# A change to a kernel

A Trainium2 kernel in raw Bass. Each change is traced through the code before it is run; then its result is given, and at the end why.

## The inputs

From the reference program:

~~~python
D_MODEL = 1024
BATCH = 1
SEQ = 512
DEPTH = 2
HEAD_DIM = 64
SWA_Q_HEADS = 8
SWA_KV_HEADS = 2
SWA_GROUP = SWA_Q_HEADS // SWA_KV_HEADS
SWA_WINDOW = 128
MOBA_HEADS = 8
MOBA_BLOCK = 256
MOBA_TOPK = 3
MOBA_Q_CHUNK = 128
HGRN_HEADS = 8
HGRN_DK = D_MODEL // HGRN_HEADS
HGRN_DV = D_MODEL // HGRN_HEADS
HGRN_WIDTH = HGRN_HEADS * HGRN_DK
HGRN_CHUNK = 64
D_FF = 2816
N_EVEN = (DEPTH + 1) // 2
N_ODD = DEPTH // 2
DEEPNORM_ALPHA = (2 * DEPTH) ** 0.25
DEEPNORM_BETA = (8 * DEPTH) ** -0.25
FFN_RES_WEIGHT = 0.5
LN_EPS = 1e-5
RMS_EPS = 1e-6
ATTN_SCALE = HEAD_DIM ** -0.5
SWA_Q_W = SWA_Q_HEADS * HEAD_DIM
SWA_KV_W = SWA_KV_HEADS * HEAD_DIM
MOBA_W = MOBA_HEADS * HEAD_DIM
EVEN_SPLITS = (SWA_Q_W, SWA_Q_W + SWA_KV_W, SWA_Q_W + 2 * SWA_KV_W,
               SWA_Q_W + 2 * SWA_KV_W + MOBA_W, SWA_Q_W + 2 * SWA_KV_W + 2 * MOBA_W)
EVEN_IN_WIDTH = SWA_Q_W + 2 * SWA_KV_W + 3 * MOBA_W
EVEN_OUT_WIDTH = SWA_Q_W + MOBA_W
_drawn_inputs = setup_inputs
def setup_inputs(seed: int = 0) -> dict:
    key = jax.random.key(seed)
    ks = jax.random.split(key, 13)
    f32 = jnp.float32
    def nrm(k, shape, scale):
        return jax.random.normal(k, shape, f32) * scale
    return {
        "x": nrm(ks[0], (BATCH, SEQ, D_MODEL), 1.0),
        "ffn_w1": nrm(ks[1], (DEPTH, 2, D_MODEL, D_FF), D_MODEL ** -0.5),
        "ffn_w3": nrm(ks[2], (DEPTH, 2, D_MODEL, D_FF), D_MODEL ** -0.5),
        "ffn_w2": nrm(ks[3], (DEPTH, 2, D_FF, D_MODEL), D_FF ** -0.5 * DEEPNORM_BETA),
        "ln_g": 1.0 + nrm(ks[4], (DEPTH, 3, D_MODEL), 0.02),
        "ln_b": nrm(ks[5], (DEPTH, 3, D_MODEL), 0.02),
        "attn_w_in": nrm(ks[6], (N_EVEN, D_MODEL, EVEN_IN_WIDTH), D_MODEL ** -0.5),
        "attn_sinks": nrm(ks[7], (N_EVEN, SWA_Q_HEADS), 1.0),
        "attn_w_out": nrm(ks[8], (N_EVEN, EVEN_OUT_WIDTH, D_MODEL), EVEN_OUT_WIDTH ** -0.5 * DEEPNORM_BETA),
        "hgrn_w_in": nrm(ks[9], (N_ODD, D_MODEL, 4 * HGRN_WIDTH), D_MODEL ** -0.5),
        "hgrn_norm_g": 1.0 + nrm(ks[10], (N_ODD, HGRN_DV), 0.02),
        "hgrn_w_out": nrm(ks[11], (N_ODD, HGRN_WIDTH, D_MODEL), HGRN_WIDTH ** -0.5 * DEEPNORM_BETA),
        "hgrn_lower_bounds": nrm(ks[12], (DEPTH, HGRN_WIDTH), 0.1),
    }
def setup_inputs(seed=0):
    import zlib
    import numpy as np
    out = dict(_drawn_inputs(seed))
    spreads = {}
    factors = {'attn_sinks': 8.0, 'hgrn_norm_g': 23.349, 'hgrn_lower_bounds': 8.0}
    for name, (base, spread) in spreads.items():
        noise = np.random.default_rng([zlib.crc32(name.encode()), seed]).standard_normal(out[name].shape)
        drawn = base * np.exp(spread * noise) if base else spread * noise
        out[name] = __import__('jax').numpy.asarray(drawn.astype(out[name].dtype))
    for name, factor in factors.items():
        out[name] = (out[name] * factor).astype(out[name].dtype)
    return out
~~~

## The kernel

This version passes the check below. Parts that the changes do not touch are left out, as marked.

~~~python
import numpy as np
import concourse.bass as bass
from concourse import mybir
from contextlib import ExitStack
F32 = mybir.dt.float32
F32R = mybir.dt.float32r
ALU = mybir.AluOpType
ACT = mybir.ActivationFunctionType
AX = mybir.AxisListType
P = 128
D = 1024
T = 512
DFF = 2816
NT = T // P
DC = D // P
GW = 256
NG = DFF // GW
SLAB = 2048
RING = 3
HALF = D // 2
ALPHA = 4.0 ** 0.25
LN_EPS = 1e-5 / (ALPHA * ALPHA)
RMS_EPS = 1e-6
LEVELS = [1, 2, 4, 8, 16, 32, 64]
MASK_STEPS = 1 + 2 * len(LEVELS)
TABLE_STEPS = 4 * 3 + 4 * 2
ARENA = 15360
FREE_AT_START = 4
HD = 64
SCALE = HD ** -0.5
SLOPES = [2.0 ** (-8.0 * (i + 1) / 16) for i in range(16)]
WINDOW = 128
FAR = 1.0e30
PHASES = [("ffn", (0, 0), (0, 0), 0.5), ("attn", 0, (0, 1), 1.0), ("ffn", (0, 1), (0, 2), 0.5),
          ("ffn", (1, 0), (1, 0), 0.5), ("hgrn", 0, (1, 1), 1.0), ("ffn", (1, 1), (1, 2), 0.5)]
SIZES = {"ffn": (3 * NG, NG - 1, NG), "attn": (13, 4, 4), "hgrn": (20, 4, 4)}
def layout(phases):
    out, s, k, h = [], 0, 0, 0
    for ph in phases:
        out.append((s, k, h))
        sizes = SIZES[ph[0]]
        s, k, h = s + sizes[0], k + sizes[1], h + sizes[2]
    return out, s
HGRN_PART = {"q": 0, "f": 1, "v": 2, "g": 3}
MIXER_SLABS = {
# ... lines 46 to 52 left out
UNITS = [0, 4, 8, 16, 24]
TURN_OUT_AT = {5: 0, 12: 1, 19: 2}
WITHOUT_FILL = (17, 20, 22)
def mixer_slabs(kind):
    first, between = MIXER_SLABS[kind]
    return first + [x for names in between for x in names] + [("down", 3)]
def mixer_blocks(kind):
    return 2 * sum(name != "down" for name, _ in mixer_slabs(kind))
def blocks_until(kind, name, group):
    slabs = mixer_slabs(kind)
    return 2 * sum(x[0] != "down" for x in slabs[:slabs.index((name, group)) + 1])
def mixer_schedule(kind):
    quarters = iter([("quarter", s, c) for s in range(2, len(mixer_slabs(kind)) - 1) for c in range(4)])
    def fill(n):
        return [next(quarters) for _ in range(n)]
# ... lines 68 to 79 left out
    for g in range(4):
        own = [("level", g, a) for a in range(0 if g == 0 else 2, 8)] + [("turn_keys", g), ("updates", g)]
        n = 4 * len(MIXER_SLABS[kind][1][g]) - 4
        for at, step in enumerate(own):
            steps += [step] + fill(n * (at + 1) // len(own) - n * at // len(own))
        steps.append(("outputs", g))
        if g < 3:
# ... lines 87 to 92 left out
def splits(plan, urgent, reach):
    out = {}
    for at, step in enumerate(plan):
        if step[0] == "quarter" and step[2] == 3:
            near = [i for i in range(at + 1, min(at + 1 + reach, len(plan))) if plan[i][0] in urgent]
            out.setdefault(near[0] if near else at, []).append(step[1] + RING)
    return out
SWA_UNIT = ([(0, [0]), (1, [0, 1]), (2, [1, 2]), (3, [2, 3])], P)
MOBA_UNITS = [([(0, [0]), (2, [0, 1, 2]), (1, [0, 1])], 0), ([(3, [0, 1, 2, 3])], 0)]
def attention_unit(u):
    if u < 8:
        return u, SWA_UNIT[0], SWA_UNIT[1], True
    return 8 + (u - 8) // 2, *MOBA_UNITS[u % 2], u % 2 == 1
def decay_at(m):
    return 2 * T - 4 * T // m
def two_bank_units(u):
    return min(u, 8) + (max(u - 8, 0) + 1) // 2
def build_trunk(nc, x_in, w1, w3, w2, ln_g, ln_b, aw_in, sinks, aw_out, hw_in, hnorm, hw_out, lbs_in, out,
                phases=None):
    phases = PHASES if phases is None else phases
    bases, n_slabs = layout(phases)
    ffn_index = [sum(p[0] == "ffn" for p in phases[:n]) for n in range(len(phases))]
    last_phase = len(phases) - 1
    before = [[p[0] for p in phases[:n] if p[0] != "ffn"] for n in range(len(phases))]
    block_base = [sum(mixer_blocks(kind) for kind in kinds) for kinds in before]
    out_base = [8 * len(kinds) for kinds in before]
    with ExitStack() as ctx:
        def sb(name, shape, dt=F32):
            return ctx.enter_context(nc.sbuf_tensor(name, shape, dt))
        def sem(name):
            return ctx.enter_context(nc.semaphore(name))
# ... lines 124 to 141 left out
        psum = ctx.enter_context(nc.psum_tensor("psum", [P, 8 * T], F32))
        bank = [psum[:, i * T:(i + 1) * T] for i in range(8)]
        arena = sb("arena", [P, ARENA])
        cursor = [0]
        def cut(*shape):
            n = int(np.prod(shape))
            part = arena[:, cursor[0]:cursor[0] + n]
            cursor[0] += n
            assert cursor[0] <= ARENA
            if len(shape) == 2:
                return part.rearrange("p (a b) -> p a b", b=shape[1])
            if len(shape) == 3:
                return part.rearrange("p (a b c) -> p a b c", b=shape[1], c=shape[2])
            return part
# ... lines 156 to 178 left out
        def last_h(part, j):
            return part[:, 2 * j:2 * j + 2, T // 2:T]
        neg_max = sb("neg_max", [P, 3, 4])
        sums = sb("sums", [P, 4, 4])
        sink_part = sb("sink_part", [P, 4, 4])
        inv_sum = sb("inv_sum", [P, 4])
        total = sb("total", [P, 4])
        sink_b = sb("sink_b", [P, 8])
        neg_sink = sb("neg_sink", [P, 8])
        norm_b = sb("norm_b", [P, P])
        lb_rows = sb("lb_rows", [16, P])
        lb_t = sb("lb_t", [P, 2, 8])
        lb_m = sb("lb_m", [P, 8])
        lb_e = sb("lb_e", [P, 2, 8])
        lb_r = sb("lb_r", [P, 8])
        lower = sb("lower", [P, 8])
        span = sb("span", [P, 8])
        pair_mask_f = hid[:, 0, 0:7 * 64].rearrange("p (a b) -> p a b", b=64)
        pair_mask = sb("pair_mask", [P, 7, 64], mybir.dt.uint8)
        mean_sq = sb("mean_sq", [P, 8])
        rms_in = sb("rms_in", [P, 8])
        rms = sb("rms", [P, 8])
        x_loaded = [sem(f"x_loaded{t}") for t in range(NT)]
        ident_zeroed = sem("ident_zeroed")
        consts_ready = sem("consts_ready")
        raw_landed = [sem(f"raw_landed{i}") for i in range(RING)]
        hi_ready = sem("hi_ready")
        lo_ready = sem("lo_ready")
        up1_done = sem("up1_done")
        up3_done = sem("up3_done")
        gate_done = sem("gate_done")
        hid_done = sem("hid_done")
        h_hi_done = sem("h_hi_done")
        h_lo_done = sem("h_lo_done")
        y_done = sem("y_done")
        first_down_of_two = sem("first_down_of_two")
        y_added = sem("y_added")
        par_loaded = [sem(f"par_loaded{i}") for i in range(2)]
        stat_done = sem("stat_done")
        var_ready = sem("var_ready")
        rstd_ready = sem("rstd_ready")
        centred = sem("centred")
        ln_done = sem("ln_done")
        turn_done = sem("turn_done")
        xt_hi_done = sem("xt_hi_done")
        xt_lo_done = sem("xt_lo_done")
        out_stored = sem("out_stored")
        small_loaded = sem("small_loaded")
        lb_turned = sem("lb_turned")
        lb_exp = sem("lb_exp")
        set_up = sem("set_up")
        masks_step = sem("masks_step")
        proj_done = sem("proj_done")
        proj_kept = sem("proj_kept")
        kv_halves = sem("kv_halves")
        kv_copied = [sem(f"kv_copied{i}") for i in range(2)]
        scores_done = sem("scores_done")
        scores_kept = sem("scores_kept")
        max_ready = sem("max_ready")
        neg_max_ready = sem("neg_max_ready")
        exp_done = sem("exp_done")
        probs_turned = sem("probs_turned")
        probs_t_act = sem("probs_t_act")
        probs_t_dve = sem("probs_t_dve")
        head_done = sem("head_done")
        head_kept = sem("head_kept")
        out_turned = sem("out_turned")
        keys_ready = sem("keys_ready")
        level_done = sem("level_done")
        level_kept = sem("level_kept")
        level_step = sem("level_step")
        gate_normed = sem("gate_normed")
        keys_turned = sem("keys_turned")
        keys_tok_ready = sem("keys_tok_ready")
        updates_done = sem("updates_done")
        states_ready = sem("states_ready")
        outputs_done = sem("outputs_done")
        squares_done = sem("squares_done")
        rms_asked = sem("rms_asked")
        rms_ready = sem("rms_ready")
        normed_ready = sem("normed_ready")
        users = []
        for n, ph in enumerate(phases):
            K0 = bases[n][1]
            if ph[0] == "ffn":
                G0 = NG * ffn_index[n]
                users += [(up1_done, 2 * G0 + 2, 2), (up3_done, 2 * G0 + 2, 2)]
                for g in range(1, NG - 1):
                    users += [(up1_done, 2 * (G0 + g) + 2, 2), (y_done, 8 * (K0 + g), 8),
                              (up3_done, 2 * (G0 + g) + 2, 2)]
                users += [(up1_done, 2 * (G0 + NG), 2), (up3_done, 2 * (G0 + NG), 2),
                          (first_down_of_two, ffn_index[n] + 1, 1), (y_done, 8 * (K0 + NG - 1), 8)]
            else:
                blocks = block_base[n]
                for name, g in mixer_slabs(ph[0]):
                    if name == "down":
                        users.append((y_done, 8 * (K0 + g + 1), 8))
                    else:
                        blocks += 2
                        users.append((proj_done, blocks, 2))
        LAST_BANKS = bank[4:8] + bank[0:4]
        def proj_bank(s, j):
            return 2 * s + j if s < 2 else j
        block = ctx.enter_context(nc.Block())
        def upto(at, i, by=1):
            return at if i is None else at + by * i
        @block.sync
        def _(sp):
            def load_slab(s, src, i=None):
                if s >= RING or i is not None:
                    sp.wait_ge(lo_ready, upto(s - RING + 1, i, RING))
                dst = raw[:, s % RING, :]
                sp.dma_start(dst.rearrange("p (c n) -> p c n", n=src.shape[-1]), src).then_inc(raw_landed[s % RING], 16)
            def load_params(n):
                l, k = phases[n][2]
                if n:
                    sp.wait_ge(ln_done, NT * n)
                sp.dma_start(lng[:], ln_g[l, k:k + 1, :].broadcast_to([P, D])).then_inc(par_loaded[0], 16)
                sp.dma_start(lnb[:], ln_b[l, k:k + 1, :].broadcast_to([P, D])).then_inc(par_loaded[1], 16)
            def up_slab(w, g):
                return w[:, bass.ds(g * GW, GW)].rearrange("(c p) n -> p c n", p=P)
            def down_slab(w, g):
                return w[bass.ds(g * GW, GW), :].rearrange("(c p) n -> p c n", p=P)
            def load_x(t):
                sp.dma_start(x[:, t, :], x_in[0, t * P:(t + 1) * P, :]).then_inc(x_loaded[t], 16)
            def load_small():
                sp.dma_start(sink_b[:], sinks[0:1, :].broadcast_to([P, 8])).then_inc(small_loaded, 16)
                sp.dma_start(norm_b[:], hnorm[0:1, :].broadcast_to([P, P])).then_inc(small_loaded, 16)
                sp.dma_start(lb_rows[:], lbs_in.rearrange("l (h k) -> (l h) k", k=P)).then_inc(small_loaded, 16)
            load_x(0)
            for n, (kind, wi, _, _) in enumerate(phases):
                s0 = bases[n][0]
                if kind == "ffn":
                    l, f = wi
                    a, b, c = w1[l, f], w3[l, f], w2[l, f]
                    load_slab(s0, up_slab(a, 0))
                    if n == 0:
                        load_x(1)
                    load_slab(s0 + 1, up_slab(b, 0))
                    if n == 0:
                        load_x(2)
# ... lines 320 to 358 left out
        def _(pool):
# ... lines 360 to 365 left out
            def then(op):
                op.then_inc(masks_step, 1)
                steps[0] += 1
                pool.wait_ge(masks_step, steps[0])
            def distances(table, tile, keys, window):
                n = len(keys) * P
                then(pool.iota(table, pattern=[[-1, n]], base=(tile - keys[0]) * P, channel_multiplier=1,
                               allow_small_or_imprecise_dtypes=True))
                then(pool.affine_select(out=table, in_=table, compare_op=ALU.is_ge, fill=FAR,
                                        base=(tile - keys[0]) * P, pattern=[[-1, n]], channel_multiplier=1))
                if window:
                    then(pool.affine_select(out=table, in_=table, compare_op=ALU.is_ge, fill=FAR,
                                            base=WINDOW - 1 - (tile - keys[0]) * P, pattern=[[1, n]],
                                            channel_multiplier=-1))
            def attention_tables():
                for table, (tiles, _) in [(dist_swa, SWA_UNIT), (dist_moba[0], MOBA_UNITS[0]), (dist_moba[1], MOBA_UNITS[1])]:
                    at = 0
                    for tile, keys in tiles:
                        distances(table[:, at:at + len(keys) * P], tile, keys, table is dist_swa)
                        at += len(keys) * P
            then(pool.memset(pair_mask_f, 1.0))
            for a, m in enumerate(LEVELS):
# ... lines 388 to 390 left out
                then(pool.affine_select(out=view, in_=view, compare_op=ALU.is_ge, fill=0.0, base=m - 1,
                                        pattern=[[2 * m, 64 // m], [0, m]], channel_multiplier=-1))
            def low(s, i=None):
                pool.wait_ge(hi_ready, upto(s + 1, i, RING))
                pool.tensor_tensor(w_lo[:, s % RING, :], raw[:, s % RING, :], w_hi[:, s % RING, :].bitcast(F32),
                                   ALU.subtract).then_inc(lo_ready, 1)
            def norm_powers(n, tiles):
                for t in tiles:
                    pool.wait_ge(var_ready, NT * n + t + 1)
                    pool.tensor_tensor(rstd[:, t:t + 1], vareps[:, t:t + 1], neghalf[:, 0:1],
                                       ALU.pow).then_inc(rstd_ready, 1)
            pool.wait_ge(lo_ready, 2)
            low(2)
            for n, (kind, _, _, _) in enumerate(phases):
# ... lines 405 to 413 left out
                else:
# ... lines 415 to 419 left out
                    split_at = splits(plan, ("outputs",), 2)
                    for at, step in enumerate(plan):
                        if step[0] == "quarter" and step[2] == 3 and slabs[step[1]][0] == "g":
                            g = slabs[step[1]][1]
                            pool.wait_ge(small_loaded, 48)
                            pool.wait_ge(proj_kept, block_base[n] + blocks_until(kind, "g", g))
                            view = out_gate[:, g % 2].rearrange("p t (h n) -> p (t h) n", n=P)
                            pool.tensor_tensor(view, view, norm_b[:, None, :].broadcast_to([P, 8, P]),
                                               ALU.mult).then_inc(gate_normed, 1)
                        if step[0] == "outputs":
                            pool.wait_ge(rms_asked, step[1] + 1)
                            pool.tensor_tensor(rms[:], rms_in[:], neghalf[:], ALU.pow).then_inc(rms_ready, 1)
                        for s in split_at.get(at, ()):
                            if s <= len(slabs) and s0 + s < n_slabs:
                                low(s0 + s)
# ... lines 435 to 439 left out
        def _(act):
            def high(s, i=None):
                act.wait_ge(raw_landed[s % RING], upto(16 * (s // RING + 1), i, 16))
                if s >= RING:
                    used, count, by = users[s - RING]
                    act.wait_ge(used, upto(count, i, by))
                act.activation(w_hi[:, s % RING, :], raw[:, s % RING, :], ACT.Copy).then_inc(hi_ready, 1)
            def turn_high(turn, t):
                for b in range(2):
                    act.wait_ge(turn_done, 8 * turn + 2 * t + b + 1)
                    act.activation(xt_hi[:, 4 * b:4 * b + 4, t * P:(t + 1) * P],
                                   bank[4 + 2 * (t % 2) + b].rearrange("p (c n) -> p c n", n=P),
                                   ACT.Copy).then_inc(xt_hi_done, 1)
            def gates(G, i=None):
                for j in range(2):
                    act.wait_ge(up1_done, upto(2 * G + j + 1, i, 2))
                    if G:
                        act.wait_ge(hid_done, upto(2 * (G - 1) + j + 1, i, 2))
                    act.activation(gate[:, j, :], bank[j][:], ACT.Silu).then_inc(gate_done, 1)
            def hid_high(G, K, i=None):
                for j in range(2):
                    act.wait_ge(hid_done, upto(2 * G + j + 1, i, 2))
                    if K:
                        act.wait_ge(y_done, upto(8 * K, i, 8))
                    act.activation(h_hi[:, j, :], hid[:, j, :], ACT.Copy).then_inc(h_hi_done, 1)
            def turn_all_high(turn, spare_slab):
                turn_high(turn, 0)
                turn_high(turn, 1)
                high(spare_slab)
                turn_high(turn, 2)
                turn_high(turn, 3)
# ... lines 471 to 514 left out
            def exponentials(u):
                head, tiles, _, _ = attention_unit(u)
                act.wait_ge(neg_max_ready, u + 1)
                at = 0
                for n_, (tile, keys) in enumerate(tiles):
                    part = probs[:, u % 3, at:at + len(keys) * P]
                    op = act.activation(part, part, ACT.Exp, bias=neg_max[:, u % 3, n_:n_ + 1],
                                        accum_out=sums[:, head % 4, tile:tile + 1])
                    at += len(keys) * P
                if head < 8:
                    op = act.activation(sink_part[:, head % 4, :], neg_max[:, u % 3, :], ACT.Exp,
                                        bias=sink_b[:, head:head + 1])
                op.then_inc(exp_done, 1)
            def probs_first_bank(u):
                act.wait_ge(probs_turned, u + 1)
                act.activation(probs_t[:, u % 2, 0:4 * P], bank[4], ACT.Copy).then_inc(probs_t_act, 1)
            def turned_out_high(outs, K, last):
                for j in range(2):
                    act.wait_ge(out_turned, outs + j + 1)
                    src, dst = bank[4 + j], h_hi[:, j, :]
                    if last:
                        src, dst = src.rearrange("p (c n) -> p c n", c=2), last_h(xt_hi, j)
                    elif K:
                        act.wait_ge(y_done, 8 * K)
                    act.activation(dst, src, ACT.Copy).then_inc(h_hi_done, 1)
            for n, (kind, _, _, _) in enumerate(phases):
                s0, K0, H0 = bases[n]
# ... lines 542 to 562 left out
                else:
# ... lines 564 to 570 left out
                    split_at = splits(plan, ("turn_out", "outputs"), 1)
                    for at, step in enumerate(plan):
                        if step[0] == "quarter":
                            name = slabs[step[1]][0]
# ... lines 575 to 591 left out
                        elif step[0] == "turn_out":
                            turned_out_high(outs + 2 * step[1], K0 + step[1], step[1] == 3)
                        for s in split_at.get(at, ()):
                            if s0 + s < n_slabs:
                                high(s0 + s)
# ... lines 597 to 599 left out
        def _(dve):
            def turn_low(turn, t):
                for b in range(2):
                    dve.wait_ge(xt_hi_done, 8 * turn + 2 * t + b + 1)
                    part = (slice(None), slice(4 * b, 4 * b + 4), slice(t * P, (t + 1) * P))
                    dve.tensor_tensor(xt_lo[part], bank[4 + 2 * (t % 2) + b].rearrange("p (c n) -> p c n", n=P),
                                      xt_hi[part].bitcast(F32), ALU.subtract).then_inc(xt_lo_done, 1)
            def hiddens(G, i=None):
                for j in range(2):
                    dve.wait_ge(gate_done, upto(2 * G + j + 1, i, 2))
                    dve.wait_ge(up3_done, upto(2 * G + j + 1, i, 2))
                    dve.tensor_tensor(hid[:, j, :], bank[2 + j][:], gate[:, j, :], ALU.mult).then_inc(hid_done, 1)
            def hid_low(H, i=None):
                for j in range(2):
                    dve.wait_ge(h_hi_done, upto(2 * H + j + 1, i, 2))
                    dve.tensor_tensor(h_lo[:, j, :], hid[:, j, :], h_hi[:, j, :].bitcast(F32),
                                      ALU.subtract).then_inc(h_lo_done, 1)
            def add_piece(K, k, weight, banks, i=None):
                t, half = divmod(k, 2)
                dve.wait_ge(y_done, upto(8 * K + k + 1, i, 8))
                part = x[:, t, half * HALF:(half + 1) * HALF]
                dve.scalar_tensor_tensor(out=part, in0=banks[k % len(banks)][:], scalar=weight / ALPHA, in1=part,
                                         op0=ALU.mult, op1=ALU.add).then_inc(y_added, 1)
            chain = [0]
            def then(op):
                op.then_inc(stat_done, 1)
                chain[0] += 1
                dve.wait_ge(stat_done, chain[0])
            def logits(u):
                head, tiles, col, _ = attention_unit(u)
                width = sum(len(keys) for _, keys in tiles) * P
                table = dist_swa if u < 8 else dist_moba[u % 2]
                dve.wait_ge(scores_done, u + 1)
                if u >= 3:
                    dve.wait_ge(probs_turned, u - 2)
                lg = probs[:, u % 3, 0:width]
                dve.scalar_tensor_tensor(out=lg, in0=table, scalar=-SLOPES[head],
                                         in1=psum[:, 2 * T + col:2 * T + col + width],
                                         op0=ALU.mult, op1=ALU.add).then_inc(scores_kept, 1)
                dve.wait_ge(scores_kept, u + 1)
                at = 0
                for n_, (tile, keys) in enumerate(tiles):
                    op = dve.tensor_reduce(neg_max[:, u % 3, n_:n_ + 1], probs[:, u % 3, at:at + len(keys) * P],
                                           AX.X, ALU.max, negate=True)
                    at += len(keys) * P
                if head < 8:
                    op.then_inc(max_ready, 1)
                    dve.wait_ge(max_ready, u + 1)
                    op = dve.tensor_scalar(neg_max[:, u % 3, :], neg_max[:, u % 3, :], neg_sink[:, head:head + 1],
                                           None, ALU.min)
                op.then_inc(neg_max_ready, 1)
            def probs_second_bank(u):
                blocks = sum(len(keys) for _, keys in attention_unit(u)[1])
                if blocks > 4:
                    dve.wait_ge(probs_turned, u + 1)
                    dve.tensor_copy(probs_t[:, u % 2, 4 * P:blocks * P],
                                    bank[5][:, 0:(blocks - 4) * P]).then_inc(probs_t_dve, 1)
            def keep_head(u):
                head, _, _, ends = attention_unit(u)
                if not ends:
                    return
                dve.wait_ge(head_done, head + 1)
                dve.wait_ge(exp_done, u + 1)
                sum_ = sums[:, head % 4, :]
                if head < 8:
                    then(dve.tensor_tensor(total[:], sum_, sink_part[:, head % 4, :], ALU.add))
                    sum_ = total[:]
                then(dve.reciprocal(inv_sum[:], sum_))
                dve.tensor_tensor(att_out[head // 4 % 2][:, :, (head % 4) * HD:(head % 4 + 1) * HD],
                                  bank[6 + head % 2][:, 0:NT * HD].rearrange("p (t n) -> p t n", n=HD),
                                  inv_sum[:, :, None].broadcast_to([P, NT, HD]), ALU.mult).then_inc(head_kept, 1)
            def decays_and_keys(g, j, first_block):
                head = 2 * g + j
                dve.wait_ge(proj_kept, first_block + blocks_until("hgrn", "f", g) - 1 + j)
                dve.tensor_scalar(decay[:, g % 2, j, :], sig_pos[:, j, :], span[:, head:head + 1],
                                  lower[:, head:head + 1], ALU.mult, ALU.add)
                dve.tensor_scalar(ks[:, g % 2, j, :], sig_neg[:, j, :], span[:, head:head + 1], None,
                                  ALU.mult).then_inc(keys_ready, 1)
            def level(g, a):
                q_, k_, par = qp[:, g % 2], ks[:, g % 2], g % 2
                dve.wait_ge(level_done, 8 * g + a + 1)
                if a == 0:
                    for h in range(2):
                        dve.tensor_tensor(within[:, h, :].rearrange("p (c t) -> p c t", t=P),
                                          bank[2 + h].rearrange("p (c t) -> p c t", t=P),
                                          ident[:, None, :].broadcast_to([P, 4, P]), ALU.mult)
                    dve.tensor_tensor(q_, q_, decay[:, par], ALU.mult).then_inc(level_kept, 1)
                    dve.wait_ge(level_kept, 8 * g + 1)
                    return
                m = LEVELS[a - 1]
                n_ = T // (2 * m)
                pairs = "p h (b two e) -> p (h b) two e"
                at = within[:].rearrange(pairs, two=2, e=m)[:, :, 1, :]
                dst = at.rearrange("p (x b) e -> p x b e", b=64 // m)
                dve.copy_predicated(dst, pair_mask[:, a - 1, :].rearrange("p (b e) -> p b e", e=m)[:, None, :, :]
                                    .broadcast_to([P, 8, 64 // m, m]),
                                    bank[2 + a % 2].rearrange("p (x b e) -> p x b e", b=64 // m, e=m))
                old = decay[:, par].rearrange("p h t -> p (h t)") if m == 1 else \
                    block_decay[:, decay_at(m):decay_at(m) + 2 * T // m]
                old = old.rearrange("p (b two) -> p b two", two=2)
                qv = q_.rearrange(pairs, two=2, e=m)[:, :, 1, :]
                kv = k_.rearrange(pairs, two=2, e=m)[:, :, 0, :]
                dve.tensor_tensor(qv, qv, old[:, :, 0:1].broadcast_to([P, 2 * n_, m]), ALU.mult)
                dve.tensor_tensor(kv, kv, old[:, :, 1:2].broadcast_to([P, 2 * n_, m]), ALU.mult)
                dve.tensor_tensor(block_decay[:, decay_at(2 * m):decay_at(2 * m) + 2 * n_], old[:, :, 0],
                                  old[:, :, 1], ALU.mult).then_inc(level_kept, 1)
                dve.wait_ge(level_kept, 8 * g + a + 1)
            def states(g):
                dve.wait_ge(updates_done, g + 1)
                for c in range(3):
                    for h in range(2):
                        upd = bank[2 + h][:, c * P:(c + 1) * P]
                        if c == 0:
                            op = dve.tensor_copy(state[:, h, 0, :], upd)
                        else:
                            whole = block_decay[:, decay_at(P) + 4 * h + c:decay_at(P) + 4 * h + c + 1]
                            op = dve.scalar_tensor_tensor(out=state[:, h, c, :], in0=state[:, h, c - 1, :],
                                                          scalar=whole, in1=upd, op0=ALU.mult, op1=ALU.add)
                    if c < 2:
                        then(op)
                op.then_inc(states_ready, 1)
            def mean_squares(g):
                dve.wait_ge(squares_done, 2 * g + 2)
                then(dve.tensor_reduce(mean_sq[:], squares, AX.X, ALU.add))
                dve.tensor_scalar(rms_in[:], mean_sq[:], 1.0 / P, RMS_EPS, ALU.mult, ALU.add).then_inc(rms_asked, 1)
            def norm_outputs(g):
                dve.wait_ge(rms_ready, g + 1)
                dve.wait_ge(gate_normed, g + 1)
                dve.wait_ge(keys_tok_ready, 2 * g + 2)
                for t in range(NT):
                    for h in range(2):
                        op = dve.scalar_tensor_tensor(
                            out=normed[:, t, h * P:(h + 1) * P],
                            in0=bank[4 + t // 2][:, (t % 2) * GW + h * P:(t % 2) * GW + (h + 1) * P],
                            scalar=rms[:, 2 * t + h:2 * t + h + 1], in1=out_gate[:, g % 2, t, h * P:(h + 1) * P],
                            op0=ALU.mult, op1=ALU.mult)
                op.then_inc(normed_ready, 1)
            def last_down_and_norm(n, K, weight):
                def add_pieces(t):
                    for k in (2 * t, 2 * t + 1):
                        add_piece(K, k, weight, LAST_BANKS)
                def moments(t):
                    dve.wait_ge(y_added, FREE_AT_START + 8 * K + 2 * t + 1)
                    dve.bn_stats(stats[:, 0, :], x[:, t, 0:HALF])
                    dve.wait_ge(y_added, FREE_AT_START + 8 * K + 2 * t + 2)
                    then(dve.bn_stats(stats[:, 1, :], x[:, t, HALF:D]))
                    then(dve.bn_aggr(meanvar[:, t, :], stats[:, :, :]))
                    dve.tensor_scalar(vareps[:, t:t + 1], meanvar[:, t, 1:2], LN_EPS, None,
                                      ALU.add).then_inc(var_ready, 1)
                def normalise(t):
                    if t == 0:
                        dve.wait_ge(par_loaded[0], 16 * (n + 1))
                        dve.wait_ge(par_loaded[1], 16 * (n + 1))
                    dve.scalar_tensor_tensor(out=x[:, t, :], in0=x[:, t, :], scalar=meanvar[:, t, 0:1],
                                             in1=lng[:], op0=ALU.subtract, op1=ALU.mult).then_inc(centred, 1)
                    dve.wait_ge(centred, NT * n + t + 1)
                    dve.wait_ge(rstd_ready, NT * n + t + 1)
                    dve.scalar_tensor_tensor(out=x[:, t, :], in0=x[:, t, :], scalar=rstd[:, t:t + 1],
                                             in1=lnb[:], op0=ALU.mult, op1=ALU.add).then_inc(ln_done, 1)
                def low_(t):
                    if n < last_phase:
                        turn_low(n + 1, t)
                add_pieces(0)
                moments(0)
                add_pieces(1)
                moments(1)
                normalise(0)
                normalise(1)
                if phases[n][0] != "ffn":
                    add_pieces(2)
                low_(0)
                low_(1)
                if phases[n][0] == "ffn":
                    add_pieces(2)
                moments(2)
                add_pieces(3)
                moments(3)
# ... lines 777 to 780 left out
            def first_low(s):
                dve.wait_ge(hi_ready, s + 1)
                dve.tensor_tensor(w_lo[:, s, :], raw[:, s, :], w_hi[:, s, :].bitcast(F32),
                                  ALU.subtract).then_inc(lo_ready, 1)
# ... lines 785 to 793 left out
            dve.wait_ge(set_up, 1)
            dve.tensor_tensor(lb_t[:], lb_t[:], lb_m[:, None, :].broadcast_to([P, 2, 8]),
                              ALU.subtract).then_inc(set_up, 1)
            dve.wait_ge(lb_exp, 2)
# ... lines 798 to 803 left out
            dve.wait_ge(small_loaded, 48)
            dve.tensor_scalar(neg_sink[:], sink_b[:], -1.0, None, ALU.mult)
            dve.wait_ge(masks_step, MASK_STEPS)
            dve.tensor_copy(pair_mask[:], pair_mask_f).then_inc(set_up, 1)
            dve.wait_ge(set_up, 5)
            for n, (kind, _, _, weight) in enumerate(phases):
# ... lines 810 to 867 left out
        def _(pe):
            def three(out_, w, xs, first, last):
                pe.matmul(out_, w[0], xs[0], start=first, stop=False)
                pe.matmul(out_, w[0], xs[1], start=False, stop=False)
                return pe.matmul(out_, w[1], xs[0], start=False, stop=last)
            def features(out_, slot, j, tok):
                for c in range(DC):
                    cols = slice(c * GW + j * P, c * GW + (j + 1) * P)
                    mm = three(out_, (w_hi[:, slot, cols], w_lo[:, slot, cols]),
                               (xt_hi[:, c, tok], xt_lo[:, c, tok]), c == 0, c == DC - 1)
                return mm
            def turn(turn_no, t):
                if t >= 2:
                    pe.wait_ge(xt_lo_done, 8 * turn_no + 2 * (t - 1))
                if turn_no:
                    pe.wait_ge(ln_done, NT * (turn_no - 1) + t + 1)
                else:
                    pe.wait_ge(x_loaded[t], 16)
                for b in range(2):
                    for c in range(4):
                        mm = pe.transpose(bank[4 + 2 * (t % 2) + b][:, c * P:(c + 1) * P],
                                          x[:, t, (4 * b + c) * P:(4 * b + c + 1) * P], ident[:])
                    mm.then_inc(turn_done, 1)
            def up(s, G, done, freed, b0, i=None):
                pe.wait_ge(lo_ready, upto(s + 1, i, RING))
                for j in range(2):
                    pe.wait_ge(freed, upto(2 * G - 1 + j, i, 2))
                    features(bank[b0 + j], s % RING, j, slice(0, T)).then_inc(done, 1)
            def begin(n, first_two):
                K = bases[n][1]
# ... lines 898 to 917 left out
                first_two(1, 1, (0, 1))
            def down(s, K, H, i=None):
                for t in range(NT):
                    down_quarter(s, K, H, t, bank[4:8], i)
            def left_operand(c, t, last):
                if last:
                    in_half = slice(t % 2 * P, t % 2 * P + P)
                    return last_h(xt_hi, c)[:, t // 2, in_half], last_h(xt_lo, c)[:, t // 2, in_half]
                return h_hi[:, c, t * P:(t + 1) * P], h_lo[:, c, t * P:(t + 1) * P]
            def down_quarter(s, K, H, t, banks, i=None, last=False):
                slot = s % RING
                if t == 0:
# ... lines 930 to 941 left out
                def part(which, tiles):
                    slot = (s + which) % RING
                    for t in tiles:
                        for half in range(2):
                            for c in range(2):
                                cols = slice(c * D + half * HALF, c * D + (half + 1) * HALF)
                                mm = three(LAST_BANKS[2 * t + half][:], left_operand(c, t, which == 1),
                                           (w_hi[:, slot, cols], w_lo[:, slot, cols]),
                                           which == 0 and c == 0, which == 1 and c == 1)
                            if which:
                                mm.then_inc(y_done, 1)
                    return mm
# ... lines 954 to 967 left out
            def token_tiles(out_, slot, tiles, n_, first_col):
                for t in tiles:
                    at = t * n_ % T
                    tok = slice(t * P, (t + 1) * P)
                    for c in range(DC):
                        cols = slice(c * GW + first_col, c * GW + first_col + n_)
                        mm = three(out_[:, at:at + n_], (xt_hi[:, c, tok], xt_lo[:, c, tok]),
                                   (w_hi[:, slot, cols], w_lo[:, slot, cols]), c == 0, c == DC - 1)
                return mm
            def mixer_first_two(s0, slabs):
                def first_two(s, half, tiles):
                    for j in tiles:
                        out_ = bank[proj_bank(s, j)]
                        if slabs[s][0] == "kv" and j == 1:
                            mm = token_tiles(out_, (s0 + s) % RING, [2 * half, 2 * half + 1], P, P)
                        else:
                            tok = slice(half * T // 2, (half + 1) * T // 2)
                            mm = features(out_[:, tok], (s0 + s) % RING, j, tok)
                        if half:
                            mm.then_inc(proj_done, 1)
                return first_two
            def ffn_first_two(s0):
                def first_two(s, half, tiles):
                    tok = slice(half * T // 2, (half + 1) * T // 2)
                    for j in tiles:
                        mm = features(bank[2 * s + j][:, tok], (s0 + s) % RING, j, tok)
                        if half:
                            mm.then_inc((up1_done, up3_done)[s], 1)
                return first_two
# ... lines 997 to 1014 left out
            def scores(u, blocks_needed):
# ... lines 1016 to 1020 left out
                pe.wait_ge(proj_kept, blocks_needed)
                if u == 0:
                    pe.wait_ge(kv_copied[0], 16)
                    pe.wait_ge(kv_copied[1], 16)
                at = 2 * T + col
                for tile, keys in tiles:
                    kt = k_swa[rows, g, :] if head < 8 else k_moba[rows, g % 2, (head % 4) // 2, :]
                    mm = pe.matmul(psum[:, at:at + len(keys) * P],
                                   q_t[rows, g % 2, (head % 4) // 2, tile * P:(tile + 1) * P],
                                   kt[:, keys[0] * P:(keys[-1] + 1) * P], start=True, stop=True)
                    at += len(keys) * P
                mm.then_inc(scores_done, 1)
            def turn_probs(u, H):
                blocks = sum(len(keys) for _, keys in attention_unit(u)[1])
                pe.wait_ge(exp_done, u + 1)
                if u:
                    pe.wait_ge(probs_t_act, u)
                    pe.wait_ge(probs_t_dve, two_bank_units(u))
                if H:
                    pe.wait_ge(h_lo_done, 2 * H)
                for b in range(blocks):
                    mm = pe.transpose(psum[:, 4 * T + b * P:4 * T + (b + 1) * P],
                                      probs[:, u % 3, b * P:(b + 1) * P], ident[:])
                mm.then_inc(probs_turned, 1)
            def weigh_values(u, blocks_needed):
                head, tiles, _, ends = attention_unit(u)
                pe.wait_ge(proj_kept, blocks_needed)
                pe.wait_ge(probs_t_act, u + 1)
                pe.wait_ge(probs_t_dve, two_bank_units(u + 1))
                if head >= 2:
                    pe.wait_ge(head_kept, head - 1)
                b = 0
                for tile, keys in tiles:
                    for key in keys:
                        v_ = v_swa[:, key, (head // 4) * HD:(head // 4 + 1) * HD] if head < 8 else \
                            v_moba[:, (head // 4) % 2, key, (head % 4) * HD:(head % 4 + 1) * HD]
                        mm = pe.matmul(bank[6 + head % 2][:, tile * HD:(tile + 1) * HD],
                                       probs_t[:, u % 2, b * P:(b + 1) * P], v_,
                                       start=key == keys[0], stop=key == keys[-1])
                        b += 1
                if ends:
                    mm.then_inc(head_done, 1)
            def level_products(g, a, blocks_needed):
                if a == 0:
                    pe.wait_ge(proj_kept, blocks_needed)
                    pe.wait_ge(keys_ready, 2 * g + 2)
                    if g:
                        pe.wait_ge(states_ready, g)
                else:
                    pe.wait_ge(level_kept, 8 * g + a)
                for h in range(2):
                    for c in range(4):
                        chunk = slice(c * P, (c + 1) * P)
                        if a == 0:
                            out_, rhs = bank[2 + h][:, chunk], qp[:, g % 2, h, chunk]
                        else:
                            m = LEVELS[a - 1]
                            out_ = bank[2 + a % 2][:, (4 * h + c) * 64:(4 * h + c + 1) * 64]
                            rhs = qp[:, g % 2, h, chunk].rearrange("p (b two e) -> p b two e", two=2, e=m)[:, :, 1, :]
                        mm = pe.matmul(out_, ks[:, g % 2, h, chunk], rhs, start=True, stop=True)
                mm.then_inc(level_done, 1)
            def turn_keys(g, H):
                pe.wait_ge(level_kept, 8 * g + 8)
                if H:
                    pe.wait_ge(h_lo_done, 2 * H)
                for h in range(2):
                    for c in range(4):
                        mm = pe.transpose(bank[4 + h][:, c * P:(c + 1) * P], ks[:, g % 2, h, c * P:(c + 1) * P], ident[:])
                    mm.then_inc(keys_turned, 1)
            def updates(g, blocks_needed):
                pe.wait_ge(keys_tok_ready, 2 * g + 2)
                pe.wait_ge(proj_kept, blocks_needed)
                for h in range(2):
                    for c in range(3):
                        mm = pe.matmul(bank[2 + h][:, c * P:(c + 1) * P], keys_tok[:, h, c * P:(c + 1) * P],
                                       values[:, g % 2, c, h * P:(h + 1) * P], start=True, stop=True)
                mm.then_inc(updates_done, 1)
            def outputs(g):
                pe.wait_ge(states_ready, g + 1)
                for c in range(4):
                    for h in range(2):
                        out_ = bank[4 + c // 2][:, (c % 2) * GW + h * P:(c % 2) * GW + (h + 1) * P]
                        chunk = slice(c * P, (c + 1) * P)
                        mm = pe.matmul(out_, within[:, h, chunk], values[:, g % 2, c, h * P:(h + 1) * P],
                                       start=True, stop=c == 0)
                        if c:
                            mm = pe.matmul(out_, qp[:, g % 2, h, chunk], state[:, h, c - 1, :], start=False, stop=True)
                    if c % 2:
                        mm.then_inc(outputs_done, 1)
            def turn_out(src):
                for j in range(2):
                    for t in range(NT):
                        mm = pe.transpose(bank[4 + j][:, t * P:(t + 1) * P], src[:, t, j * P:(j + 1) * P], ident[:])
                    mm.then_inc(out_turned, 1)
            pe.wait_ge(consts_ready, 2)
            for n, (kind, _, _, _) in enumerate(phases):
                s0, K0, H0 = bases[n]
                if kind == "ffn":
                    G0 = NG * ffn_index[n]
                    begin(n, ffn_first_two(s0))
                    with pe.Fori(0, NG - 2) as i:
                        up(s0 + 2, G0 + 1, up1_done, gate_done, 0, i)
                        down(s0 + 3, K0, H0, i)
                        up(s0 + 4, G0 + 1, up3_done, hid_done, 2, i)
                    up(s0 + 3 * NG - 4, G0 + NG - 1, up1_done, gate_done, 0)
                    up(s0 + 3 * NG - 3, G0 + NG - 1, up3_done, hid_done, 2)
                    last_downs(n, s0 + 3 * NG - 2, K0 + NG - 2, H0 + NG - 1)
                else:
                    slabs, plan = mixer_slabs(kind), mixer_schedule(kind)
                    banks = bank[0:2] if kind == "attn" else bank[6:8]
                    first = block_base[n]
                    block = first + 4
                    turned = outs = 0
                    begin(n, mixer_first_two(s0, slabs))
                    for step in plan:
                        what, g = step[0], step[1]
                        if what == "quarter":
                            name, group = slabs[step[1]]
                            if name == "down":
                                if step[2] == 0 and kind == "attn":
                                    pe.wait_ge(proj_kept, block)
                                down_quarter(s0 + step[1], K0 + group, H0 + group, step[2], banks)
                            else:
                                if kind == "attn" and step[2] == 0:
                                    downs = sum(x[0] == "down" for x in slabs[:step[1]])
                                    pe.wait_ge(y_added, 8 * (K0 + downs) + FREE_AT_START)
                                projected(s0 + step[1], name, step[2], block)
                                block += step[2] % 2
                        elif what == "scores":
                            group = attention_unit(step[1])[0] // 4
                            scores(step[1], first + blocks_until(kind, "q", group))
                        elif what == "turn_probs":
                            turn_probs(step[1], H0 + outs)
                            turned = step[1] + 1
                        elif what == "values":
                            group = attention_unit(step[1])[0] // 4
                            weigh_values(step[1], first + (blocks_until(kind, "vb", group) if group > 1 else 2))
                        elif what == "level":
                            level_products(g, step[2], first + blocks_until(kind, "q", g))
                        elif what == "turn_keys":
                            turn_keys(g, H0 + g)
# ... lines 1162 to 1178 left out
_INS = ["x", "ffn_w1", "ffn_w3", "ffn_w2", "ln_g", "ln_b", "attn_w_in", "attn_sinks", "attn_w_out",
        "hgrn_w_in", "hgrn_norm_g", "hgrn_w_out", "hgrn_lower_bounds"]
def kernel(**inputs):
    import concourse.bacc as bacc
    from concourse.bass_utils import run_bass_kernel_spmd
    nc = bacc.Bacc("TRN2", target_bir_lowering=False, num_devices=1)
    arrays, args = {}, []
    for name in _INS:
        a = np.ascontiguousarray(inputs[name])
        arrays[f"in_{name}"] = a
        args.append(nc.dram_tensor(f"in_{name}", a.shape, mybir.dt.from_np(a.dtype), kind="ExternalInput").ap())
    args.append(nc.dram_tensor("out_x", (1, T, D), F32, kind="ExternalOutput").ap())
    build_trunk(nc, *args)
    return run_bass_kernel_spmd(nc, [arrays], core_ids=[0]).results[0]["out_x"]
~~~

## The check

Each version is built for the chip and then run in the instruction-level simulator with its race detector on. The run must end, and the outputs must be finite and agree with the reference within bounds. A version can fail by a data race, a semaphore race, a deadlock, NaN or inf, wrong values, a read of memory that it has not written, or a refusal by the build. The simulator fills memory that was never written with NaN and refuses most reads of bytes that still belong to an earlier tile.

## Change 1, to the kernel above

~~~diff
--- before.py
+++ after.py
@@ -246,7 +246,7 @@
         keys_ready = sem("keys_ready")
         level_done = sem("level_done")
         level_kept = sem("level_kept")
-        level_step = sem("level_step")
+        level_merged = sem("level_merged")
         gate_normed = sem("gate_normed")
         keys_turned = sem("keys_turned")
         keys_tok_ready = sem("keys_tok_ready")
@@ -690,10 +690,6 @@
                 n_ = T // (2 * m)
                 pairs = "p h (b two e) -> p (h b) two e"
                 at = within[:].rearrange(pairs, two=2, e=m)[:, :, 1, :]
-                dst = at.rearrange("p (x b) e -> p x b e", b=64 // m)
-                dve.copy_predicated(dst, pair_mask[:, a - 1, :].rearrange("p (b e) -> p b e", e=m)[:, None, :, :]
-                                    .broadcast_to([P, 8, 64 // m, m]),
-                                    bank[2 + a % 2].rearrange("p (x b e) -> p x b e", b=64 // m, e=m))
                 old = decay[:, par].rearrange("p h t -> p (h t)") if m == 1 else \
                     block_decay[:, decay_at(m):decay_at(m) + 2 * T // m]
                 old = old.rearrange("p (b two) -> p b two", two=2)
@@ -703,6 +699,13 @@
                 dve.tensor_tensor(kv, kv, old[:, :, 1:2].broadcast_to([P, 2 * n_, m]), ALU.mult)
                 dve.tensor_tensor(block_decay[:, decay_at(2 * m):decay_at(2 * m) + 2 * n_], old[:, :, 0],
                                   old[:, :, 1], ALU.mult).then_inc(level_kept, 1)
+                dst = at.rearrange("p (x b) e -> p x b e", b=64 // m)
+                if 7 * g + a > 1:
+                    dve.wait_ge(level_merged, 7 * g + a - 1)
+                dve.copy_predicated(dst, pair_mask[:, a - 1, :].rearrange("p (b e) -> p b e", e=m)[:, None, :, :]
+                                    .broadcast_to([P, 8, 64 // m, m]),
+                                    bank[2 + a % 2].rearrange("p (x b e) -> p x b e", b=64 // m, e=m)) \
+                    .then_inc(level_merged, 1)
                 dve.wait_ge(level_kept, 8 * g + a + 1)
             def states(g):
                 dve.wait_ge(updates_done, g + 1)
~~~

### Trace

1. Hunks, in order.
 - Semaphore `level_step` becomes `level_merged`.
 - `copy_predicated` leaves the head of `level(g, a)`. It read `bank[2 + a % 2]` and `pair_mask` and wrote `within`.
 - It returns after the `block_decay` product, which increments `level_kept`. It now has a self wait `level_merged >= 7g+a-1` and an increment of `level_merged`. `at` is still formed before `dst`.

2. The rename: does any printed line still use `level_step`? The printed functions name only `level_done` and `level_kept`, so the declaration looks unused. A use in the omitted lines cannot be read.

3. Count of `level_merged`. Levels 1 to 7 increment it once each, so before (g,a) there have been 7g+a-1 increments.
 - g=0, a=1: 7g+a is 1, and the wait is skipped.
 - a=2: waits 1, one made.
 - a=7: waits 6, six made.
 - g=1, a=1: waits 7, seven made.
 - g=3, a=7: waits 27, 27 made.

 All increments and waits are on VectorE, so there is no hang and no ambiguous count.

4. Values. Do the three products disturb what the copy reads? They write `qp`, `ks` and `block_decay`; the copy reads the PSUM bank and the mask and writes `within`. Operands and dtypes are unchanged from a legal instruction. `within` from level 0 is covered by `dve.wait_ge(level_kept, 8 * g + 1)`. The merged result is numerically the same.

5. Inside a group: can TensorE overwrite a bank that the copy still reads? Level a+1 writes the other bank, so nothing overlaps there. Level a+2 returns to the bank after `pe.wait_ge(level_kept, 8 * g + a + 2)`, which level a+1's `block_decay` product meets. That product follows copy a on VectorE, which the Trainium skill's TensorE page calls strict FIFO. Example a=1, g=0: the copy reads bank 3, and level 3 writes bank 3 after count 3, made by level 2's product behind copy 1. The old code also let a later product's increment stand for the copy. This closes for a = 1 to 5.

6. Last trips. Copy 6 reads bank 2. Level 7's product is queued behind it and makes count 8g+8, so copy 6 is covered for anything after that count. Copy 7 reads bank 2+1 = 3 and is queued after that same count 8g+8. No later level follows in this group to cover it.

7. Who writes bank 3 next? `turn_keys(g)` waits `level_kept >= 8g+8`, writes banks 4 and 5, and increments `keys_turned`. Then `updates(g)` waits `keys_tok_ready >= 2g+2` and `proj_kept`, and with h=1 writes `bank[2 + h][:, c * P:(c + 1) * P]`: bank 3, columns 0 to 383. Copy 7 reads all 512 columns of bank 3. Before the change, count 8g+8 came after copy 7; now it comes before.

8. Does another wait restore that edge? No printed TensorE, ScalarE, GpSimd or sync line waits on `level_merged`. The increment of `keys_tok_ready` is in omitted code. None of the printed VectorE helpers makes it, and VectorE itself waits for it in `norm_outputs`, which points to ScalarE evacuating banks 4 and 5. `h_lo_done` in `turn_keys` is waited before the transposes and concerns an earlier hidden. For g=0 it counts work of the phase before. `states_ready` comes only after the updates.

9. Fill quarters between `turn_keys` and `updates`: could they carry an edge? Down quarters may wait on `y_added`, which VectorE makes, and in a later group that could follow copy 7. In group 0 no mixer output exists before `outputs(0)`, so its fill would be projections, whose weight path is `hi_ready` and `lo_ready` from ScalarE and GpSimd. The bodies of `projected` and the loops are left out, so an incidental edge cannot be ruled out.

10. `within` for its consumer: `outputs(g)` waits `states_ready >= g+1`, made by VectorE after copy 7 in queue order. The next level 0 also comes after. TensorE's next level-0 writes of banks 2 and 3 wait for `states_ready`. These all close; the gap is only between copy 7 and `updates(g)`.

11. The PSUM page of the Trainium skill makes a TensorE write and a VectorE read of the same bank and quadrant a collision unless ordered. On a likely timeline the copy finishes first, because transposes and evacuations intervene, but elapsed time is not an edge. The forecast is a data race on bank 3, first in group 0 between level 7's `copy_predicated` and the update matmuls. The doubt is an unseen edge in the omitted loops. Deadlock and wrong values rank far behind.

Verdict before the run: it fails with a data race (chance of passing: 30 in 100).

### Result

The version failed with a data race.

~~~text
PsumBankConflict: PSUM bank conflict (core 0): PE WRITE(psum) and the earlier DVE READ(psum) both use PSUM bank 3, partitions 0-31, and nothing orders them: the earlier instruction is DVE instruction #748 and engine PE is only synchronized with DVE instructions through #747.
Prior Instruction I-2619 : DVE CopyPredicated wait:S[level_merged]>=6 out=[dt.float32@arena_set+11328:[[15360, 128], [128, 8], [1, 64]]] in=[dt.uint8@pair_mask_set+384:[[448, 128], [0, 8], [1, 64]], dt.float32@psum_set+1536:[[4096, 128], [1, 512]]]  update:S[level_merged]++1
Current Instruction I-7300 :  PE Matmult out=[dt.float32@psum_set+1536:[[4096, 128], [1, 128]]] in=[dt.float32@arena_set+6272:[[15360, 128], [1, 128]], dt.float32@arena_set+12800:[[15360, 128], [1, 128]]] start_tensor_calc=True stop_tensor_calc=True tile_size=(128, 128) tile_position=(0, 0) 
~~~

## Trying a fix

Steps 6 to 8 found it. The message's `level_merged>=6` is copy 7 of group 0, DVE #748; count 8, in #747, precedes it. The PE write at 1536 is the first bank 3 product in `updates`, which needs `level_merged` at 7g+7.

~~~diff
--- before.py
+++ after.py
@@ -1092,4 +1092,5 @@
                     mm.then_inc(keys_turned, 1)
             def updates(g, blocks_needed):
+                pe.wait_ge(level_merged, 7 * g + 7)
                 pe.wait_ge(keys_tok_ready, 2 * g + 2)
                 pe.wait_ge(proj_kept, blocks_needed)
~~~

By `updates(g)`, exactly 7g+7 copies have been made, so the wait orders copy 7 before the bank 3 writes. Copy 7 depends on level products already issued, not on updates, so no cycle arises. The next group's increments follow the counted ones on VectorE, so the count is unambiguous. Next-group writes to banks 2 and 3 keep their `states_ready` edge. A second fault in omitted code remains a small risk. Chance of passing: 93 in 100.

The patched version passed the check.

The pass confirms that the missing edge was the last copy of a group against `updates(g)`, and that the added wait makes no deadlock; the patched version was not run on a chip. The patch cures the fault and keeps the whole change. It gives up an overlap: the h=0 products write bank 2, which copy 7 does not read, yet they wait too. That #747 is the `block_decay` product is likely, not printed.

## Why change 1 failed

The deciding rule is in the message and in the Trainium skill's PSUM page: a TensorE write and a VectorE read of one bank and quadrant must be ordered. In the passing kernel the copy stood before the product, so the last count of `level_kept` covered it. On a chip an overlap would raise `PSUM_COLLISION` and return wrong data. Whether the transposes and evacuation in between always leave time is not run, so harm is possible but unproven.

The trace in hindsight. The forecast was right, with the right cause. Step 7 decided it: "now it comes before", and steps 5 and 6, which set the last copy apart from the earlier ones, hold. The waits of 1, 6, 7 and 27 on `level_merged` hold as well. Steps 2, 8 and 9 leaned on left-out lines: a use of `level_step`, the increment of `keys_tok_ready`, and the bodies of `projected` and the loops. The failing run settles that none of them gives the edge in group 0, and that the build does not trip on the rename. The patched version passed with one wait added on the edge that step 8 found missing.

To carry over. When a PSUM read is moved behind the instruction whose increment other engines wait on, check the last trip of the loop as well: here the increments of later trips, queued behind the earlier reads, cover them, but the last read has no such increment behind it. Unless another wait already orders that read before the bank's next writer, it needs one of its own.
